# A change to a kernel

A Trainium2 kernel in Tile. Each change is traced through the code before it is run; then its result is given, and at the end why.

## The inputs

From the reference program:

~~~python
D_MODEL = 1024
BATCH = 1
SEQ = 512
DEPTH = 2
N_MIXERS = 2
PLE_DIM = 256
ATT_HEADS = 16
ATT_HEAD_DIM = 64
ATT_WIDTH = ATT_HEADS * ATT_HEAD_DIM
QUERY_BLOCK = 128
REC_HEADS = 8
REC_KEY_DIM = 128
REC_VAL_DIM = 128
REC_WIDTH = REC_HEADS * REC_KEY_DIM
REC_VWIDTH = REC_HEADS * REC_VAL_DIM
CHUNK = 64
N_ATT_LAYERS = (DEPTH + 1) // 2
N_REC_LAYERS = DEPTH // 2
EPS = 1e-6
DEPTH_2 = 1
GRID_W = 64
F32 = jnp.float32
HY_WIDTH = D_MODEL // 4
NA_HEAD_DIM = 64
NA_WIDTH = D_MODEL // 2
NA_HEADS = NA_WIDTH // NA_HEAD_DIM
POOL_WIDTH = D_MODEL // 4
POOL_WINDOWS = (2, 4, 8, 16)
POOL_GROUPS = len(POOL_WINDOWS)
POOL_GROUP_DIM = POOL_WIDTH // POOL_GROUPS
IN_WIDTH = 3 * HY_WIDTH + 3 * NA_WIDTH + POOL_WIDTH
SHORT_CONV = 3
FILTER_EMB = 33
FILTER_BANDS = (FILTER_EMB - 1) // 2
FILTER_HIDDEN = 64
DECAY_FAST = 0.3
DECAY_SLOW = 1.5
DECAY_TARGET = 1e-2
NA_KH_MAX = 8
NA_KW = 16
N_EXPERTS = 16
EC_CAPACITY = 2
EXPERT_FF = 2 * D_MODEL
_drawn_inputs = setup_inputs
def setup_inputs(seed=0):
    out = dict(first_inputs(seed))
    for name, value in second_inputs(seed + 1).items():
        if name != "x":
            out[name + "_2"] = value
    return out
def setup_inputs(seed=0):
    import zlib
    import numpy as np
    out = dict(_drawn_inputs(seed))
    spreads = {}
    factors = {'norm1_g_2': 3.758,
     'hy_short_b_2': 5.734,
     'hy_f_b1_2': 7.269,
     'hy_f_b2_2': 6.978,
     'hy_f_freq_2': 8.0,
     'na_rpb_2': 8.0,
     'mix_norm_g_2': 5.281,
     'norm2_g_2': 6.831,
     'final_g_2': 2.952}
    for name, (base, spread) in spreads.items():
        noise = np.random.default_rng([zlib.crc32(name.encode()), seed]).standard_normal(out[name].shape)
        drawn = base * np.exp(spread * noise) if base else spread * noise
        out[name] = __import__('jax').numpy.asarray(drawn.astype(out[name].dtype))
    for name, factor in factors.items():
        out[name] = (out[name] * factor).astype(out[name].dtype)
    return out
~~~

## The kernel

This version passes the check below. Parts that the changes do not touch are left out, as marked.

~~~python
import itertools
import math
from contextlib import ExitStack
import numpy as np
import concourse.bass as bass
import concourse.tile as tile
from concourse import mybir
F32 = mybir.dt.float32
F32R = mybir.dt.float32r
BF16 = mybir.dt.bfloat16
U8 = mybir.dt.uint8
AF = mybir.ActivationFunctionType
OP = mybir.AluOpType
AX = mybir.AxisListType
PSUM = bass.MemoryType.PSUM
DRAM = bass.MemoryType.DRAM
S = 512
D = 1024
# ... lines 19 to 34 left out
GIX = {n: i for i, n in enumerate(GROUPS)}
NAW = (0, 8, 24, 32)
# ... lines 37 to 40 left out
def prepare(I):
    f = {k: np.ascontiguousarray(np.asarray(v)) for k, v in I.items()}
# ... lines 43 to 67 left out
    for i in range(2):
        mats[f"av{i}"] = wi[:, 2048 + 512 * i:2560 + 512 * i]
# ... lines 70 to 99 left out
    o["tmask"] = np.triu(np.ones((128, 128), np.float32))
# ... lines 101 to 132 left out
    rpb = f["na_rpb_2"][0]
    nab = np.full((8, 3, 8, 16, 8, 32), -1e30, np.float32)
    for n, jj in enumerate((0, 1, 3)):
        for cc in range(16):
            c = 16 * jj + cc
            cs = min(max(c - 8, 0), 48)
            for i in range(16):
# ... lines 140 to 145 stand in the diff
    wr = np.zeros((128, 8, 32), np.float32)
    wr[:, :, :16] = f["w_router_2"][0].reshape(8, 128, 16).transpose(1, 0, 2)
    o["wr"] = wr
    o["fg"] = f["final_g_2"][None]
    o["slots"] = np.tile((np.arange(128) % 64).astype(np.float32), (128, 1))
    o["sel"] = np.tile(np.eye(32, 16, dtype=np.float32), (4, 1))
    o["before"] = np.tril(np.ones((128, 128), np.float32), -1)
    o["cmask"] = np.triu(np.full((128, 128), 1e30, np.float32), 1)
    return o
def void(_):
    return None
class Tiles:
# ... lines 158 to 163 left out
    def __call__(self, n):
        return self.first.pop(n) if n in self.first else self.make(n)
class Kern:
    def __init__(self, ctx, tc, I, dbg=None):
        self.ctx, self.tc, self.nc, self.I, self.dbg = ctx, tc, tc.nc, I, dbg or {}
        nc = self.nc
        self.const = ctx.enter_context(tc.tile_pool(name="const", bufs=1))
        self.H = ctx.enter_context(tc.tile_pool(name="pers", bufs=1)).tile([128, 8, 512], F32, name="H")
        self.dram = ctx.enter_context(tc.tile_pool(name="scratch", bufs=1, space=DRAM))
# ... lines 173 to 175 left out
        nc.scalar.dma_start(out=self.cols, in_=I["cols"])
        self.ident = c.tile([128, 128], F32, name="ident")
        nc.scalar.dma_start(out=self.ident, in_=I["ident"])
        self.identb = c.tile([128, 128], BF16, name="identb")
        nc.gpsimd.tensor_copy(self.identb, self.ident)
        self.ones = c.tile([128, 128], F32, name="ones")
        nc.vector.memset(self.ones, 1.0)
# ... lines 183 to 185 left out
    def consts(self, pool):
        c, nc, I = self.const, self.nc, self.I
        self.wr = c.tile([128, 8, 32], F32, name="wr")
        nc.sync.dma_start(out=self.wr, in_=I["wr"])
        nc.vector.tensor_mul(self.wr, self.wr, self.col("norm2", 0, 8)[:, :, None].to_broadcast([128, 8, 32]))
        self.sel = c.tile([128, 16], F32, name="sel")
        nc.sync.dma_start(out=self.sel, in_=I["sel"])
        self.before = c.tile([128, 128], F32, name="before")
        nc.sync.dma_start(out=self.before, in_=I["before"])
        self.slots = c.tile([128, 128], F32, name="slots")
        nc.sync.dma_start(out=self.slots, in_=I["slots"])
        self.lmask = c.tile([128, 7, 64], U8, name="lmask")
        self.tmask = c.tile([128, 128], U8, name="tmask")
        def to(out, name):
            x = pool.tile([128, 512], F32, name=name, tag="so", bufs=4)[:, :I[name].shape[1]]
            nc.sync.dma_start(out=x, in_=I[name])
# ... lines 202 to 208 left out
    def acc(self, name="acc"):
        return self.ps.tile([128, 512], F32, name=name, tag="acc", bufs=4)
    def sc(self, name="sc"):
        return self.ps.tile([128, 512], F32, name=name, tag="sc", bufs=2)
    def tp(self, name="tp"):
        return self.ps.tile([128, 512], F32, name=name, tag="tp", bufs=1)
    def av(self, name="av"):
        return self.ps.tile([128, 512], F32, name=name, tag="av", bufs=1)
    def idle(self, n, x=None):
        p = self.acc("idle")
        x = self.identb if x is None else x
        for _ in range(n):
            i = self.nc.tensor.matmul(p, x, x[:, None, :].to_broadcast([128, 4, 128]), start=True, stop=True)
# ... lines 222 to 227 left out
    def stream(self, names, between=None, first=None):
        self.seq = []
        for n in names:
            n, steps = n if isinstance(n, tuple) else (n, range(2 if n.startswith("pp") else 4))
            src = self.I["wpp"][int(n[2:])] if n.startswith("pp") else self.I["wg"][GIX[n]]
            self.seq += [(n, i, src[i]) for i in steps]
# ... lines 234 to 240 left out
    def fetch(self, w=None):
# ... lines 242 to 244 left out
        n, i, src = self.seq[self.pos]
        self.pos += 1
        if w is None:
            w = self.wp.tile([128, 2, 512], F32, name="wraw", bufs=2)
            (nc.gpsimd if n.startswith("wo") else nc.sync).dma_start(out=w, in_=src)
        hi = self.wp.tile([128, 2, 512], F32R, name="whi", bufs=self.WBUF)
        lo = self.wp.tile([128, 2, 512], F32R, name="wlo", bufs=self.WBUF)
        with self.tc.high_priority(1000):
            self.last = nc.scalar.activation(hi, w, AF.Copy)
            nc.vector.tensor_sub(lo, w, hi.bitcast(F32))
        self.ready.append((n, i, hi, lo))
    def take(self, name, i):
        n, j, hi, lo = self.ready.pop(0)
# ... lines 258 to 260 left out
    def split_x(self, X, k, src, gain=None):
        nc = self.nc
        hi, lo = X
        if gain is None:
            nc.scalar.activation(hi[:, k, :], src, AF.Copy)
            nc.vector.tensor_sub(lo[:, k, :], src, hi[:, k, :].bitcast(F32))
        else:
            nc.scalar.activation(hi[:, k, :], src, AF.Identity, scale=gain)
            nc.vector.scalar_tensor_tensor(lo[:, k, :], src, gain, hi[:, k, :].bitcast(F32), op0=OP.mult, op1=OP.subtract)
# ... lines 270 to 274 left out
    def group(self, X, name, mode, evac, fill=(), steps=(0, 1, 2, 3), apart=False):
        hi, lo = X
        accs = [self.acc() for _ in range(4)]
        fill = list(fill)
        n, ns = len(fill), len(steps)
        late = []
        for it, kh in enumerate(steps):
            wh, wl = self.take(name, kh)
            for n_ in range(8):
# ... lines 284 to 291 left out
                if last:
                    with self.tc.high_priority():
                        late.append(evac(j, accs[j]))
# ... lines 295 to 302 left out
    def sq_add(self, acc, src, first):
# ... lines 304 to 327 left out
    def silu_from(self, acc, RB, pool, n=3):
# ... lines 329 to 332 left out
        nc.scalar.activation(t, g, AF.Tanh, scale=0.5)
        nc.vector.scalar_tensor_tensor(g, t, 1.0, g, op0=OP.add, op1=OP.mult)
        return g
    def pp_proj(self, l):
        nc = self.nc
        P = tuple(self.big.tile([128, 2, 512], F32R, name=n, bufs=1) for n in ("phi", "plo"))
# ... lines 339 to 343 left out
        for half in range(2):
# ... lines 345 to 351 left out
    def tail(self, l, A, outs, gates, Xn, gain_next, fills=((), (), ())):
# ... lines 353 to 361 left out
        _, RB = self.rinv(sq, D, f"y{l}")
# ... lines 363 to 386 left out
    def open_dense(self):
        tc, ctx = self.tc, self.ctx
        self.np = ctx.enter_context(tc.tile_pool(name="np", bufs=1))
        self.wp = ctx.enter_context(tc.tile_pool(name="wp", bufs=1))
        self.xp = ctx.enter_context(tc.tile_pool(name="xp", bufs=1))
# ... lines 392 to 424 left out
    def fox_body(self, X, sq, fp):
        nc = self.nc
        I = self.I
# ... lines 428 to 431 left out
        def norm():
            nonlocal r, RB
            r, RB = self.rinv(sq[0], D, "x")
        QT, KT_ = {}, {}
# ... lines 436 to 462 left out
        nc.scalar.activation(e, e, AF.Exp, scale=-1.0)
# ... lines 464 to 481 left out
        def unit(b, i):
# ... lines 483 to 491 left out
            for a in range(2):
                sl = slice(a * 64, a * 64 + 64)
                for x, y in ((qh, kh), (qh, kl), (ql, kh)):
                    nc.tensor.matmul(ss[a][:, :n], x[sl, i * 128:n], y[sl, :n], start=y is kh and x is qh, stop=False,
                                     skip_group_check=True)
# ... lines 497 to 507 left out
        def turn(b, i):
# ... lines 509 to 557 left out
    def bound_flag(self):
        nc = self.nc
        with self.tc.tile_pool(name="lbp", bufs=1) as hp:
# ... lines 561 to 567 left out
    def hgrn(self, X, sq, fast):
        A = self.X2()
        with self.tc.tile_pool(name="hgrn", bufs=1) as hp:
# ... lines 571 to 575 left out
    def hgrn_fast(self, X, sq, A, hp):
        nc = self.nc
        aa, bb, nb_ = self.aa, self.bb, self.nbb
        r, RB = self.rinv(sq, D, "u1")
# ... lines 580 to 596 left out
        def decay(h):
# ... lines 598 to 601 left out
            B = b.rearrange("p (n h m) -> p n h m", h=2, m=64)
# ... lines 603 to 623 left out
        def scores(h):
# ... lines 625 to 627 left out
            sc = scs[h % 2]
# ... lines 629 to 650 left out
        def values(h):
            sc = scs[h % 2]
# ... lines 653 to 725 left out
    def hgrn_body(self, X, sq, A, hp):
        nc = self.nc
        aa, bb, nb_ = self.aa, self.bb, self.nbb
        r, RB = self.rinv(sq, D, "u1")
# ... lines 730 to 754 left out
        def head(h):
            q, kk, b = QT[h], KK[h], Bc[h]
            sc = hp.tile([128, 4, 512], F32, name="scT", bufs=1)
# ... lines 758 to 763 left out
            def fold(m, bsrc):
                e = hp.tile([128, 512], F32, name="lev", bufs=3)
                E, B, Q, K = (x.rearrange("p (n h m) -> p n h m", h=2, m=m) for x in (e, bsrc, q, kk))
# ... lines 767 to 772 left out
                elif m >= 64:
                    nc.vector.tensor_sub(E[:, :, 0, :], B[:, :, 0, :], ref)
                    nc.scalar.activation(E[:, :, 0, :], E[:, :, 0, :], AF.Exp, scale=-1.0)
                    nc.scalar.activation(E[:, :, 1, :], B[:, :, 1, :], AF.Exp)
                    nc.vector.tensor_mul(E[:, :, 0, :], E[:, :, 0, :], K[:, :, 0, :])
                else:
                    nc.vector.tensor_sub(e.rearrange("p (n t) -> p n t", n=n), bsrc.rearrange("p (n t) -> p n t", n=n),
                                         B[:, :, 0, m - 1:m].to_broadcast([128, n, 2 * m]))
                    nc.scalar.activation(E[:, :, 0, :], E[:, :, 0, :], AF.Exp, scale=-1.0)
# ... lines 782 to 785 left out
            for i, m in enumerate((64, 32, 16, 8, 4, 2, 1)):
                e, E = fold(m, b)
                if i % 2 == 0:
                    p = self.sc()
                off = (i % 2) * 256
                for j in range(4):
                    rhs = e[:, j * 128:j * 128 + 128].rearrange("p (n h m) -> p n h m", h=2, m=m)[:, :, 1, :]
                    nc.tensor.matmul(p[:, off + j * 64:off + j * 64 + 64], e[:, j * 128:j * 128 + 128], rhs,
                                     start=True, stop=True, skip_group_check=True)
                for j in range(4):
                    nc.vector.copy_predicated(
                        sc[:, j, 0:128].rearrange("p (n h m) -> p n h m", h=2, m=m)[:, :, 1, :],
# ... lines 798 to 801 left out
            for m in (64, 128):
                B = b2.rearrange("p (n h m) -> p n h m", h=2, m=m)
                nc.vector.tensor_add(B[:, :, 1, :], B[:, :, 1, :], B[:, :, 0, m - 1:m].to_broadcast([128, 256 // m, m]))
                e, E = fold(2 * m, b2)
                if m == 64:
                    p = self.sc()
                    for i in range(2):
                        nc.tensor.matmul(p[:, i * 128:i * 128 + 128], E[:, i, 0, :], E[:, i, 1, :],
                                         start=True, stop=True, skip_group_check=True)
                        nc.vector.tensor_copy(sc[:, 2 * i, 128:256], p[:, i * 128:i * 128 + 128])
                else:
                    p = self.sc()
                    for i in range(2):
                        nc.tensor.matmul(p[:, i * 256:i * 256 + 256], e[:, i * 128:i * 128 + 128], e[:, 256:512],
                                         start=True, stop=True, skip_group_check=True)
                        nc.scalar.activation(sc[:, i, 256 - 128 * i:512 - 128 * i], p[:, i * 256:i * 256 + 256], AF.Copy)
            o = self.av("oT")
            inp = INP[h // 4]
            for j in range(4):
                nc.tensor.matmul(o[:, j * 128:], inp[:, j, (h % 4) * 128:(h % 4) * 128 + 128], sc[:, j, :512 - 128 * j],
                                 start=j == 0, stop=j == 3, skip_group_check=True)
            nc.scalar.activation(OT[:, h, :], o, AF.Copy)
            s2 = hp.tile([128, 512], F32, name="s2", tag="lev", bufs=3)
            nc.scalar.activation(s2, o, AF.Square)
            _, rb = self.rinv(s2, 128, "o")
            nc.vector.scalar_tensor_tensor(OT[:, h, :], OT[:, h, :], self.col("onorm"), rb, op0=OP.mult, op1=OP.mult)
        def evg(g):
            def f(j, a):
                b = g * 4 + j
                sg = self.silu_from(a, RB, hp, 2)
# ... lines 832 to 842 left out
    def sin_arg(self, out, p, b, freq, fp):
# ... lines 844 to 846 left out
        nc.vector.tensor_scalar(a, p, b, freq, op0=OP.add, op1=OP.mult)
        nc.vector.tensor_scalar(k, a, 1.0 / (2 * math.pi), MAGIC, op0=OP.mult, op1=OP.add)
        nc.vector.tensor_scalar(k, k, MAGIC, None, op0=OP.subtract)
        for c in (PI2_1, PI2_2, PI2_3):
            nc.vector.scalar_tensor_tensor(a, k, -c, a, op0=OP.mult, op1=OP.add)
        nc.vector.tensor_scalar(a, a, 3.1415925, -3.1415925, op0=OP.min, op1=OP.max)
        nc.scalar.activation(out, a, AF.Sin)
    def filter(self, fp):
        nc, I = self.nc, self.I
# ... lines 856 to 862 left out
        for t, n in ((emb, "emb"), (w1, "fw1"), (w2, "fw2"), (wo, "fwo"), (hsc, "hsc"), (dec, "decay")):
            nc.scalar.dma_start(out=t, in_=I[n])
        nc.scalar.dma_start(out=dft, in_=I["dftf"].rearrange("p a b c f -> p (a b c) f"))
# ... lines 866 to 869 left out
        def layer1():
            p = self.sc()
            nc.tensor.matmul(p[:64], w1, emb, start=True, stop=True)
            self.sin_arg(h1, p[:64], b1, freq, fp)
        def layer2():
            p = self.sc()
            nc.tensor.matmul(p[:64], w2, h1, start=True, stop=True)
            self.sin_arg(h2, p[:64], b2, freq, fp)
        def taps(par, mh):
            p = self.sc()
# ... lines 880 to 882 left out
            nc.vector.tensor_mul(fb, p.rearrange("p (a c) -> p a c", a=2), dec[:, i:i + 1, :].to_broadcast([128, 2, 256]))
# ... lines 884 to 887 left out
        def spectrum(fb):
            pc, ps = self.sc(), self.sc()
            for cs, p, src in ((0, pc, hs), (1, ps, hd)):
                for par in range(2):
                    for mh in range(2):
                        nc.tensor.matmul(p[:, par * 256:par * 256 + 256], T[:, par, cs, mh, fb * 128:fb * 128 + 128],
                                         src[:, 2 * par + mh, :], start=mh == 0, stop=mh == 1, skip_group_check=True)
            o = fp.tile([128, 512], F32, name="o", tag="sk", bufs=1)
            c, cst = hsc[:, fb:fb + 1], 2.0 / 1024.0
            nc.scalar.activation(o[:, 0:256], pc[:, 256:512], AF.Copy, scale=c)
            nc.scalar.activation(o[:, 256:512], ps[:, 256:512], AF.Copy, scale=cst)
            HC, HS = H[:, 2 * fb, :], H[:, 2 * fb + 1, :]
            nc.vector.scalar_tensor_tensor(HC[:, 0:256], pc[:, 0:256], c, o[:, 0:256], op0=OP.mult, op1=OP.add)
            nc.vector.scalar_tensor_tensor(HC[:, 256:512], pc[:, 0:256], c, o[:, 0:256], op0=OP.mult, op1=OP.subtract)
            nc.vector.scalar_tensor_tensor(HS[:, 0:256], ps[:, 0:256], cst, o[:, 256:512], op0=OP.mult, op1=OP.add)
            nc.vector.scalar_tensor_tensor(HS[:, 256:512], ps[:, 0:256], -cst, o[:, 256:512], op0=OP.mult, op1=OP.add)
            if fb == 0:
                p = self.sc()
# ... lines 906 to 912 left out
    def second(self, X, sq):
        with ExitStack() as es:
            sp = es.enter_context(self.tc.tile_pool(name="second", bufs=1))
            return self.mixout(self.second_body(X, sq, sp))
    def second_body(self, X, sq, sp):
        nc, I = self.nc, self.I
        tile_ = Tiles(sp, YN=(128, 4, 512, 1), pt=(128, 512, 2), so=(128, 2, 256, 2), st=(128, 4, 4), nab=(128, 2, 256, 4),
                      k=(128, 512, 3), q=(128, 4, 128, 3), zT=(128, 2, 512, 1), YP=(128, 2, 512, 1))
        r, RB = self.rinv(sq, D, "n1")
        QT, KT_ = {}, {}
        vd = self.dram.tile([512, 512], F32, name="vd")
        vw = self.xp.tile([128, 8, 512], F32, name="vw", tag="xhi", bufs=2)
# ... lines 925 to 927 left out
            return sp.tile([128, 544], F32, name=name, tag="t2", bufs=5)
        def evqk(g):
            def f(j, a):
                b = 2 * g + j % 2
                if j < 2:
                    QT[b] = t = tile_("q")
                    nc.vector.tensor_mul(t.rearrange("p j (r c) -> p r j c", c=16), a.rearrange("p (r j c) -> p r j c", r=8, j=4),
# ... lines 935 to 941 stand in the diff
            nc.scalar.activation(t, a, AF.Copy, scale=r[:, j:j + 1])
            nc.scalar.dma_start(out=vd[j * 128:j * 128 + 128, :], in_=t)
        NB = {}
        def na(b, jp):
            ss = [self.sc(), self.sc()]
            for jj in range(2):
                j = 2 * jp + jj
# ... lines 949 to 955 stand in the diff
                NB[n] = tile_("nab")
                nc.scalar.dma_start(out=NB[n], in_=I["nab"][b, n])
            for a in range(2):
                so = tile_("so")
                st = tile_("st")
                for jj in range(2):
                    nc.vector.tensor_tensor_reduce(so[:, jj, :], NB[jp + jj][:, a, :], ss[a][:, jj * 256:jj * 256 + 256], 1.0,
# ... lines 963 to 969 left out
                t = self.tp("pt")
# ... lines 971 to 974 left out
                nc.scalar.activation(pt, t, AF.Copy)
                hd = 2 * b + a
                for jj in range(2):
                    for hf in range(2):
                        nc.tensor.matmul(o[a * 64:a * 64 + 64, jj * 128:jj * 128 + 128],
                                         vw[:, 2 * (2 * jp + jj) + hf, hd * 64:hd * 64 + 64],
                                         pt[:, jj * 256 + hf * 128:jj * 256 + hf * 128 + 128], start=hf == 0, stop=hf == 1,
                                         skip_group_check=True)
            nc.vector.tensor_copy(YN[:, b, :].rearrange("p (r j c) -> p j r c", r=8, c=16)[:, 2 * jp:2 * jp + 2],
                                  o[:, :256].rearrange("p (j r c) -> p j r c", j=2, c=16))
            if jp == 1:
                self.sq_add(sqn, YN[:, b, :], b == 0)
# ... lines 987 to 995 stand in the diff
        TF, TI = (dft[:, 8 * i:8 * i + 8, :].rearrange("p (a b c) f -> p a b c f", a=2, b=2) for i in range(2))
        x0 = sp.tile([128, 2, 512], F32, name="x0")
        zT = tile_("zT")
        def scaled(a):
            u = t2("hyp")
            nc.vector.memset(u[:, 0:1], 0.0)
            nc.vector.memset(u[:, 513:514], 0.0)
            nc.vector.tensor_mul(u[:, 1:513], a, RB)
            return u
        def conv(out, b, u):
            w = [self.col("sw", t * 6 + b) for t in range(3)]
            nc.scalar.activation(out, u[:, 1:513], AF.Identity, bias=self.col("sb", b), scale=w[1])
            nc.vector.scalar_tensor_tensor(out, u[:, 0:512], w[0], out, op0=OP.mult, op1=OP.add)
            nc.vector.scalar_tensor_tensor(out, u[:, 2:514], w[2], out, op0=OP.mult, op1=OP.add)
# ... lines 1010 to 1021 left out
        nc.scalar.dma_start(out=PW, in_=I["poolw"])
        sqp = self.np.tile([128, 512], F32, name="sqp", tag="sqacc", bufs=3)
        def evp(j, a):
# ... lines 1025 to 1030 left out
            nc.vector.tensor_mul(u[:, 16:528], a, RB)
            return lambda: pool(j - 2, u)
        def pool(b, u):
            ic = tile_("nab").rearrange("p a k -> p (a k)")
            nc.scalar.dma_start(out=ic, in_=I["icnt"][:, b, :])
# ... lines 1036 to 1048 left out
            p = self.sc()
# ... lines 1050 to 1053 left out
        Y = sp.tile([128, 8, 256], F32, name="Y")
        YV = Y.rearrange("p (a b c) f -> p a b c f", a=2, b=2)
        YH = zT
        sqh = self.sq_begin("hy")
        def zt(i):
            t = self.tp("zt")
# ... lines 1060 to 1062 left out
            nc.scalar.activation(Zn[:, :, i * 128:i * 128 + 128], t.rearrange("p (t c) -> p t c", t=4), AF.Copy)
        def spectrum(fb):
# ... lines 1065 to 1067 left out
            pc, ps = self.sc("Zc"), self.sc("Zs")
            for cs, p in ((0, pc), (1, ps)):
                for par in range(2):
                    for mh in range(2):
                        nc.tensor.matmul(p[:, par * 256:par * 256 + 256], TF[:, par, cs, mh, fb * 128:fb * 128 + 128],
                                         Zn[:, 2 * par + mh, :], start=mh == 0, stop=mh == 1, skip_group_check=True)
            o, P, Q, B = (t2(n)[:, :512] for n in ("zo", "zP", "zQ", "zB"))
            lo, up = slice(0, 256), slice(256, 512)
            V = nc.vector
            nc.scalar.activation(o[:, lo], pc[:, up], AF.Copy)
            nc.scalar.activation(o[:, up], ps[:, up], AF.Copy)
            V.tensor_add(P[:, lo], pc[:, lo], o[:, lo])
            V.tensor_sub(P[:, up], pc[:, lo], o[:, lo])
# ... lines 1081 to 1086 left out
            V.tensor_mul(o, P, HC)
# ... lines 1088 to 1097 left out
            V.tensor_mul(P, P, HS)
# ... lines 1099 to 1102 left out
            V.tensor_add(P, P, Q)
            V.tensor_sub(Sn[0], P[:, lo], P[:, up])
            V.tensor_add(Sn[1], P[:, lo], P[:, up])
# ... lines 1106 to 1108 left out
        def inverse(cb):
            p = self.sc("yh")
            for par in range(2):
                n = 0
                for fb in (1, 0):
                    for cs in range(2):
                        nc.tensor.matmul(p[:, par * 256:par * 256 + 256], YV[:, par, cs, fb, cb * 128:cb * 128 + 128],
                                         TI[:, par, cs, fb, :], start=n == 0, stop=n == 3, skip_group_check=True)
                        n += 1
            nc.vector.scalar_tensor_tensor(YH[:, cb, :].rearrange("c (m a) -> c a m", a=2), zT[:, cb, :].rearrange("c (m a) -> c a m", a=2),
                                           self.col("skip", cb), p.rearrange("c (a m) -> c a m", a=2), op0=OP.mult, op1=OP.add)
            nc.vector.tensor_mul(YH[:, cb, :], YH[:, cb, :], x0[:, cb, :])
            self.sq_add(sqh, YH[:, cb, :], cb == 0)
        def normed(y, n, sqs, name):
            _, rb = self.rinv(sqs, n * 128, name)
            for i in range(n):
                nc.vector.tensor_mul(y[:, i, :], y[:, i, :], rb)
        def into(M, at, y, part):
            for i in range(2):
                self.split_x(M, at + i, y[:, i, :], self.col("mix", part + i))
# ... lines 1129 to 1145 left out
        _, rb = self.rinv(sqn, 512, "na")
        return MA, MB, YN, rb
    def logits(self, lg, b):
        a = 32 * (b % 4)
        self.nc.tensor.matmul(lg[a:a + 32, :], self.wr[:, b, :], self.h[:, b, :], start=b < 4, stop=b >= 4, skip_group_check=True)
    def mixout(self, M):
# ... lines 1152 to 1154 left out
        lg = self.tp("lg")
        sq = self.sq_begin("x5")
        nrm = self.av("nrm")
# ... lines 1158 to 1171 left out
        def summed(t, first, last):
            for i in range(4):
                nc.tensor.matmul(nrm[:, i:i + 1], t[:, i * 128:i * 128 + 128], self.ones[:, :1], start=first and i == 0,
                                 stop=last and i == 3, skip_group_check=True)
# ... lines 1176 to 1210 left out
            mp = es.enter_context(self.tc.tile_pool(name="moe", bufs=1, reuse_waits="tile"))
            self.moe_body(R, out, mp)
    WB = 9
    PARTS = 0, 2, 1, 3
    FIRST = "w8", "w7", "w6", "w5", "w4", "w2", "w3", "ZH", "w0", "w1", "t"
    def moe_body(self, R, out, mp):
        nc, I = self.nc, self.I
        h = self.h
        lg, nrm = R
        V = nc.vector
        SEQ = [(n, i) for i in self.PARTS for n in ("mg", "mu")] + [("md", i) for i in range(4)]
        NSEQ = len(SEQ)
        W = {}
        ring = [n for n in self.FIRST if n[0] == "w"]
        turn = itertools.chain(self.FIRST, itertools.cycle(ring))
        early = {}
        def wtile():
            n = next(turn)
            if n == "t":
                return self.H.rearrange("p a c -> p (a c)")
            t = tile_(n)
            if n == "ZH":
                early["ZH"] = t
            return t
        def load(e, i):
            n, i = SEQ[i]
            W[e, n, i] = w = wtile()
            src = I[n]
            if (e, n) == (15, "md"):
                t = i // 2
                for r in range(2):
# ... lines 1242 to 1248 stand in the diff
        def preload(e, k0, k1):
            for i in range(k0, k1):
                load(e, i)
        def junk(name="junk"):
            return mp.tile([128, 512], F32, name=name, tag="junk", bufs=2)
        tile_ = Tiles(mp, ss=(128, 3, 4), xt=(128, 8, 64, 2), oh=(128, 4, 64, 2), ZH=(128, 4096, 1), res=(128, 4, 1024, 1),
                      **{f"w{i}": (128, 4096, 1) for i in range(self.WB)}, rtok=(128, 4, 1), rs=(128, 4, 1), aff=(128, 4, 16, 1),
                      mx=(128, 4, 1), cnt=(128, 3, 4, 2), rank=(128, 4, 3), fin=(128, 4, 4, 1))
        res = tile_("res")
        preload(0, 0, len(self.FIRST) - 1)
        lt = junk("lt")
        nc.scalar.activation(lt, lg, AF.Copy)
        r, mx, rs = tile_("rtok"), tile_("mx"), tile_("rs")
        nc.scalar.activation(rs, nrm[:, :4], AF.Sqrt, bias=self.eps, scale=1.0 / D)
        warm = tile_("ss")
        nc.scalar.activation(warm[:, 0:1], rs[:, 0:1], AF.Exp, scale=-1.0)
        V.reciprocal(r, rs)
        aff = tile_("aff")
        p = self.tp("lgT")
        for i in range(4):
            routed = nc.tensor.matmul(p[:, i * 16:i * 16 + 16], lt[:, i * 128:i * 128 + 128], self.sel, start=i == 0, stop=i == 3,
                                      skip_group_check=True)
        p = p[:, :64].rearrange("p (i e) -> p i e", i=4)
        V.tensor_reduce(mx, p, AX.X, OP.max)
        V.tensor_sub(aff, p, mx[:, :, None].to_broadcast([128, 4, 16]))
        V.tensor_mul(aff, aff, r[:, :, None].to_broadcast([128, 4, 16]))
        ex = nc.scalar.activation(aff, aff, AF.Exp)
        V.tensor_reduce(mx, aff, AX.X, OP.add)
        V.reciprocal(mx, mx)
        V.tensor_mul(aff, aff, mx[:, :, None].to_broadcast([128, 4, 16]))
        RANK = {}
        def rank(e):
            bc = self.tp("bc")
            for i in range(4):
                last = nc.tensor.transpose(bc[:, i * 128:i * 128 + 128], aff[:, i, e:e + 1].to_broadcast([128, 128]), self.ident)
# ... lines 1284 to 1286 left out
            for i in range(4):
                a = aff[:, i, e:e + 1]
                n = 128 * i
                V.tensor_scalar(jk[:, n:], bc[:, n:], a, 0.0, op0=OP.is_gt, op1=OP.add, accum_out=c[:, 0, i:i + 1])
                V.scalar_tensor_tensor(jk[:, n:n + 128], bc[:, n:n + 128], a, self.before, op0=OP.is_equal, op1=OP.mult,
                                       accum_out=c[:, 1, i:i + 1])
                if i:
                    V.tensor_scalar(jk[:, :n], bc[:, :n], a, 0.0, op0=OP.is_ge, op1=OP.add, accum_out=c[:, 2, i:i + 1])
            k = RANK[e] = tile_("rank")
            V.tensor_reduce(k, c.rearrange("p a i -> p i a"), AX.X, OP.add)
            return last
        XT = {}
        def gather(e):
# ... lines 1300 to 1304 left out
            Q = [self.sc("gx") for _ in range(2)]
            def rows(w, i):
                for t in range(2):
                    nc.tensor.matmul(Q[w][t * 64:t * 64 + 64, :256], oh[:, i, :], rv[:, i, t, w], start=i == 0, stop=i == 3,
                                     skip_group_check=True)
            def turn(w):
                xg = junk("xg")
                V.tensor_copy(xg[:, :256], Q[w][:, :256])
                q = self.sc("xgT")
# ... lines 1314 to 1316 left out
                V.tensor_mul(xt.rearrange("p (t w k) c -> p w k t c", t=2, w=2)[:, w],
                             q[:, :256].rearrange("p (k t c) -> p k t c", k=2, t=2),
                             self.col("norm2b", 0, 8).rearrange("p (t w k) -> p w k t", t=2, w=2)[:, w, :, :, None]
                             .to_broadcast([128, 2, 2, 64]))
            for n in range(8):
                rows(n // 4, n % 4)
                if n == 5:
                    turn(0)
            turn(1)
        OHT, Z = {}, [early["ZH"][:, :2048]]
        HH = early["ZH"][:, 2048:]
        def scat_mat(e):
            og = Z[0][:, 512:1024].rearrange("p (i c) -> p i c", i=4)
            for i in range(4):
                V.tensor_scalar(og[:, i, :], self.slots, RANK[e][:, i:i + 1], aff[:, i, e:e + 1], op0=OP.is_equal, op1=OP.mult)
            q = self.tp("ogT")
            for i in range(4):
                nc.tensor.transpose(q[:, i * 128:i * 128 + 128], og[:, i, :], self.ident)
            OHT[e] = t = Z[0][:, 1024 + 512 * (e % 2):1536 + 512 * (e % 2)]
            nc.scalar.activation(t, q, AF.Copy)
        YY = {}
        def up(e):
            G = [self.acc("g0"), self.acc("g1")]
            U = [self.acc("u0"), self.acc("u1")]
            xt = XT.pop(e)
            first = 4 if e < 15 else 0
            for at, (i, (n, A)) in enumerate(itertools.product(self.PARTS, (("mg", G), ("mu", U)))):
                w = W.pop((e, n, i))
                for k in range(2):
                    for b in range(2):
                        for t in range(2):
                            c = k * 2048 + t * 1024 + b * 512
                            mm = nc.tensor.matmul(A[b][t * 64:t * 64 + 64, :], xt[:, 2 * i + k, :], w[:, c:c + 512],
                                                  start=at < 2 and k == 0, stop=at > 5 and k == 1, skip_group_check=True)
                with self.tc.issue_after(mm.ins):
                    if e and first <= at < first + 4:
# ... lines 1353 to 1360 stand in the diff
                nc.scalar.activation(g, G[b], AF.Silu)
                V.tensor_mul(hh[:, b * 512:b * 512 + 512], g, U[b])
            if e < 15:
                with self.tc.issue_after(mm.ins):
# ... lines 1365 to 1375 stand in the diff
            for i in range(4):
                w = W.pop((e, "md", i)).rearrange("p (k d) -> p k d", k=4)
                for k in range(4):
                    kk = 4 * i + k
                    for t in range(2):
                        nc.tensor.matmul(Y[t * 64:t * 64 + 64, :], hT[:, i % 2 * 4 + k, i // 2, :], w[:, k, t * 512:t * 512 + 512],
# ... lines 1382 to 1388 stand in the diff
        def scatter(e, i):
            for t in range(2):
                q = self.sc("st")
                sl = slice(t * 64, t * 64 + 64)
                nc.tensor.matmul(q, OHT[e][sl, i * 128:i * 128 + 128], YY[e][sl, :], start=True, stop=True)
                V.tensor_add(total[:, i, t * 512:t * 512 + 512], total[:, i, t * 512:t * 512 + 512], q)
        def resid(i):
            for hf in range(2):
                q = self.acc("xt")
                for k in range(4):
                    nc.tensor.transpose(q[:, k * 128:k * 128 + 128], h[:, hf * 4 + k, i * 128:i * 128 + 128], self.ident)
                nc.scalar.activation(res[:, i, hf * 512:hf * 512 + 512], q, AF.Copy)
# ... lines 1401 to 1404 left out
            i = rank(0)
        with self.tc.issue_after(i.ins):
            for i in range(1, 4):
                resid(i)
            self.idle(self.IDLE[2])
        gather(0)
        preload(0, len(self.FIRST) - 1, len(self.FIRST))
# ... lines 1412 to 1469 stand in the diff
                nc.sync.dma_start(out=out[384:512, 512:], in_=w[:, 512:1024])
            else:
                nc.sync.dma_start(out=out[i * 128:i * 128 + 128, :], in_=w[:, :1024])
S_FOX = ["aq0", "ak0", "av0", "aq1", "av1", "ak1", "ag0", "ag1"]
S_T0 = ["ao0", "ao1", "pp0", "pg00", "pg01"]
S_REC = ["rf0", "rq0", "ri0", "rf1", "rq1", "ri1", "rg0", "rg1"]
S_T1 = ["ro0", "ro1", "pp1", "pg10", "pg11"]
S_SEC = ["nv", "hz", "hp", "qk0", "qk1"] + [(f"wo{g}", st) for st in ((3, 0), (1, 2)) for g in range(2)]
def build(ctx, tc, I, out, dbg=None):
    K = Kern(ctx, tc, I, dbg)
    nc = K.nc
    def whole(fast):
        with ExitStack() as es:
            K.np = es.enter_context(tc.tile_pool(name="np", bufs=1))
            K.wp = es.enter_context(tc.tile_pool(name="wp", bufs=1))
            K.xp = es.enter_context(tc.tile_pool(name="xp", bufs=1))
# ... lines 1486 to 1488 left out
            nc.scalar.dma_start(out=K.h, in_=I["xT"])
# ... lines 1490 to 1503 left out
def kernel(**inputs):
# ... lines 1505 to 1508 left out
    I = {n: nc.dram_tensor(n, a.shape, mybir.dt.from_np(a.dtype), kind="ExternalInput").ap() for n, a in arrays.items()}
    out = nc.dram_tensor("out_0_dram", (S, D), F32, kind="ExternalOutput").ap()
    with tile.TileContext(nc) as tc:
        with ExitStack() as ctx:
            build(ctx, tc, I, out)
    r = run_bass_kernel_spmd(nc, [arrays], core_ids=[0])
    return r.results[0]["out_0_dram"].reshape(1, S, D)
~~~

## The check

Each version is built for the chip and then run in the instruction-level simulator with its race detector on. The run must end, and the outputs must be finite and agree with the reference within bounds. A version can fail by a data race, a semaphore race, a deadlock, NaN or inf, wrong values, a read of memory that it has not written, or a refusal by the build. The simulator fills memory that was never written with NaN and refuses most reads of bytes that still belong to an earlier tile. Tile gives a tile its slot at its first write; tiles of one tag take their slots in the order in which the code first writes them, while other ready work may be reordered; a deadlock over slots is found when the kernel is built.

## Change 1, to the kernel above

~~~diff
--- before.py
+++ after.py
@@ -140,6 +140,7 @@
                 ck = cs + i
                 for r in range(8):
                     nab[:, n, r, cc, :, ck - NAW[jj]] = rpb[:, 7 - r:15 - r, ck - c + 15]
+    nab = nab.swapaxes(-1, -2)
     o["nab"] = np.ascontiguousarray(nab.reshape(4, 2, 3, 128, 256).transpose(0, 2, 3, 1, 4))
     for n, a in (("mg", "w_gate_2"), ("mu", "w_up_2"), ("md", "w_down_2")):
         o[n] = f[a][0]
@@ -935,7 +936,8 @@
                                          RB.rearrange("p (r j c) -> p r j c", r=8, j=4))
                 else:
                     KT_[b] = t = tile_("k")
-                    nc.vector.scalar_tensor_tensor(t, a, -0.125, RB, op0=OP.mult, op1=OP.mult)
+                    nc.vector.scalar_tensor_tensor(t.rearrange("p (c r) -> p r c", r=8), a.rearrange("p (r c) -> p r c", r=8), -0.125,
+                                                   RB.rearrange("p (r c) -> p r c", r=8), op0=OP.mult, op1=OP.mult)
             return f
         def evv(j, a):
             t = t2("vt")[:, :512]
@@ -949,7 +951,7 @@
                 for a in range(2):
                     sl = slice(a * 64, a * 64 + 64)
                     nc.tensor.matmul(ss[a][:, jj * 256:jj * 256 + 256], QT[b][sl, j, :],
-                                     KT_[b].rearrange("p (r c) -> p r c", c=64)[sl, :, NAW[j]:NAW[j] + 32],
+                                     KT_[b][sl, NAW[j] * 8:NAW[j] * 8 + 256],
                                      start=True, stop=True, skip_group_check=True)
             o = self.av("oN")
             for n in range(3) if jp == 0 else ():
@@ -987,9 +989,9 @@
         self.group(X, "nv", "N", evv)
         for j in range(4):
             for hf in range(2):
-                nc.scalar.dma_start(out=vw[:, 2 * j + hf, :],
-                                    in_=bass.AP(tensor=vd.tensor, offset=vd.offset + (hf * 256 + NAW[j]) * 512,
-                                                ap=[[64 * 512, 4], [512, 32], [1, 512]]))
+                nc.gpsimd.dma_start(out=vw[:, 2 * j + hf, :],
+                                    in_=bass.AP(tensor=vd.tensor, offset=vd.offset + (hf * 16 + NAW[j]) * 512,
+                                                ap=[[512, 16], [64 * 512, 8], [1, 512]]))
         dft = self.xp.tile([128, 16, 256], F32, name="dft2", tag="xlo", bufs=2)
         for i, n in enumerate(("dftf", "dfti")):
             nc.scalar.dma_start(out=dft[:, 8 * i:8 * i + 8, :], in_=I[n].rearrange("p a b c f -> p (a b c) f"))
@@ -1242,7 +1244,13 @@
                     for kh in range(2):
                         nc.sync.dma_start(out=w.rearrange("p (r a k d) -> p r a k d", r=2, a=2, k=2)[:, r, kh],
                                           in_=bass.AP(tensor=src.tensor, ap=[[4096, 128], [1024, 2], [1, 512]],
-                                                      offset=src.offset + (e * 2048 + (i % 2 * 2 + r) * 512 + kh * 2) * 1024 + t * 512))
+                                                      offset=src.offset + (e * 2048 + (i % 2 + r * 2) * 512 + kh * 2) * 1024 + t * 512))
+                return
+            if e == 15 and i == self.PARTS[-1]:
+                for k in range(2):
+                    nc.sync.dma_start(out=w[:, k * 2048:k * 2048 + 2048],
+                                      in_=bass.AP(tensor=src.tensor, ap=[[4096, 128], [1, 2048]],
+                                                  offset=src.offset + (e * 4 + i) * 128 * 4096 + k * 2048))
                 return
             nc.sync.dma_start(out=w, in_=bass.AP(tensor=src.tensor, ap=[[4096, 128], [1, 4096]],
                                                  offset=src.offset + (e * 4 + i) * 128 * 4096))
@@ -1353,8 +1361,12 @@
                         scatter(e - 1, at - first)
                     if at == 4 and e < 15:
                         rank(e + 1)
-                    if at >= 6 and e == 15:
-                        base(at - 6, self.sc())
+                    if e == 14 and 4 < at < 7:
+                        gains(at - 5)
+                    if e == 15 and at > 3:
+                        if at == 4:
+                            scat_mat(e)
+                        base(at - 4, (self.sc, self.sc, self.av, self.tp)[at - 4]("base"))
             hh, hT = HH[:, :1024], HH[:, 1024:].rearrange("p (k t c) -> p k t c", k=8, t=2)
             for b in range(2):
                 g = junk("gs")
@@ -1365,11 +1377,12 @@
                     gather(e + 1)
             hv = hh.rearrange("c (b p k) -> c b k p", b=2, k=4)
             for hf in range(2):
-                q = self.tp("hT")
+                q = self.tp("hT") if e < 15 else self.acc("hT")
                 for k in range(4):
                     nc.tensor.transpose(q[:, k * 128:k * 128 + 128], hv[:, hf, k, :], self.ident)
                 V.tensor_copy(hT[:, hf * 4:hf * 4 + 4], q.rearrange("p (k t c) -> p k t c", k=4, t=2))
-            scat_mat(e)
+            if e < 15:
+                scat_mat(e)
             return hT
         def down(e, hT):
             Y = self.av("y")
@@ -1382,7 +1395,11 @@
                                          start=kk == 0, stop=kk == 15, skip_group_check=True)
             YY[e] = y = Z[0][:, :512]
             nc.scalar.activation(y, Y, AF.Copy)
-        P = {}
+        P, FG = {}, []
+        def gains(t):
+            fg, q = FG[0], self.sc("fg")
+            nc.tensor.matmul(q, self.ones[0:1, :], fg[0:1, 1024 + t * 512:1536 + t * 512], start=True, stop=True)
+            nc.scalar.activation(fg[:, t * 512:t * 512 + 512], q, AF.Copy)
         def base(i, p):
             P[i] = p
             nc.tensor.matmul(p, self.ident, total[:, i, 512:], start=True, stop=False, skip_group_check=True)
@@ -1412,58 +1429,59 @@
         total = None
         for e in range(15):
             preload(e, len(self.FIRST) if e == 0 else 0, NSEQ)
+            if e == 14:
+                FG.append(wtile())
+                nc.sync.dma_start(out=FG[0][0:1, 1024:2048], in_=I["fg"])
             down(e, up(e))
             if e == 0:
                 total = self.H.rearrange("p (a b) c -> p a (b c)", a=4)
                 for i in range(4):
                     nc.scalar.activation(total[:, i, :], res[:, i, :], AF.Copy)
         e = 15
-        preload(e, 0, 8)
-        fg = wtile()
-        nc.sync.dma_start(out=fg[:, :1024], in_=I["fg"].to_broadcast([128, 1024]))
-        preload(e, 8, NSEQ)
+        preload(e, 0, NSEQ)
         hT = up(e)
+        fg = FG[0]
         fin, wo = tile_("fin"), wtile()
         wo = [wo[:, i * 1024:i * 1024 + 1024] for i in range(4)]
         nc.scalar.activation(fin[:, 0, 0:1], hT[:, 0, 0, 0:1], AF.Square)
         nc.scalar.activation(fin[:, 0, 0:1], fin[:, 0, 0:1], AF.Sqrt)
-        def half(t, Y, y):
-            for r in range(4):
-                w = W[e, "md", t * 2 + r // 2].rearrange("p (r k d) -> p r k d", r=2, k=4)[:, r % 2]
-                for k in range(4):
-                    m = k % 2 * 64
-                    nc.tensor.matmul(Y[m:m + 64, :], hT[:, r % 2 * 4 + k, r // 2, :], w[:, k, :], start=r == 0 and k < 2,
-                                     stop=r == 3 and k > 1, skip_group_check=True)
-            nc.scalar.activation(y[:, :256], Y[:, :256], AF.Copy)
-            V.tensor_copy(y[:, 256:], Y[:, 256:])
+        def quarter(t, n, Y):
+            w = W[e, "md", t * 2 + n // 2].rearrange("p (r k d) -> p r k d", r=2, k=4)[:, n % 2]
+            for k in range(4):
+                m = k % 2 * 64
+                nc.tensor.matmul(Y[m:m + 64, :], hT[:, n // 2 * 4 + k, n % 2, :], w[:, k, :], start=n == 0 and k < 2,
+                                 stop=n == 3 and k > 1, skip_group_check=True)
         def add(i, p, y, start):
             nc.tensor.matmul(p, OHT[e][:, i * 128:i * 128 + 128], y, start=start, stop=True, skip_group_check=True)
         def sums(i, t, z):
             nc.scalar.activation(junk(), z, AF.Square, accum_out=fin[:, i, t:t + 1])
         y = Z[0][:, :512], Z[0][:, 1024:1536]
-        Y = [self.av("y"), self.tp("y")]
-        base(2, self.acc())
-        base(3, self.acc())
-        half(0, Y[0], y[0])
+        Y = [self.acc("y") for _ in range(2)]
+        for n in range(4):
+            quarter(0, n, Y[0])
+        nc.scalar.activation(y[0], Y[0], AF.Copy)
+        quarter(1, 0, Y[1])
+        p = [self.acc() for _ in range(2)]
         for i in range(4):
-            p, z = self.acc(), total[:, i, :512]
-            add(i, p, y[0], True)
-            V.tensor_add(z, z, p)
+            z = total[:, i, :512]
+            add(i, p[i % 2], y[0], True)
+            V.tensor_add(z, z, p[i % 2])
             sums(i, 0, z)
             V.tensor_mul(wo[i][:, :512], z, fg[:, :512])
             V.tensor_scalar(fin[:, i, 2:3], fin[:, i, 0:1], 1.0 / D, EPS, op0=OP.mult, op1=OP.add)
-        half(1, Y[1], y[1])
+        for n in range(1, 4):
+            quarter(1, n, Y[1])
+        nc.scalar.activation(y[1], Y[1], AF.Copy)
         for i in range(4):
             add(i, P[i], y[1], False)
             sums(i, 1, P[i])
             f, w = fin[:, i, 3:4], wo[i]
             nc.scalar.activation(f, fin[:, i, 1:2], AF.Sqrt, bias=fin[:, i, 2:3], scale=1.0 / D)
             V.reciprocal(f, f)
-            if i % 2:
-                nc.scalar.activation(w[:, :512], w[:, :512], AF.Copy, scale=f)
+            if i < 3:
+                nc.gpsimd.tensor_mul(w[:, :512], w[:, :512], f.to_broadcast([128, 512]))
             else:
                 V.tensor_scalar(w[:, :512], w[:, :512], f, None, op0=OP.mult)
-            if i == 3:
                 nc.sync.dma_start(out=out[384:512, :512], in_=w[:, :512])
             V.scalar_tensor_tensor(w[:, 512:1024], P[i], f, fg[:, 512:1024], op0=OP.mult, op1=OP.mult)
             if i == 3:
~~~

### Trace

1. The hunks in order.
- `prepare`: `nab` swaps its last two axes, (r, cc, kr, kc) to (r, cc, kc, kr).
- `evqk`: K tile written in (c r) order by a strided `scalar_tensor_tensor`.
- `na`: key operand becomes a contiguous slice of 256 columns.
- `vw` loads: queue moves to gpsimd, order becomes 16 columns × 8 rows, offset `hf*16`.
- `load`: expert 15 `md` row blocks change from `i%2*2+r` to `i%2+r*2`; last part of expert 15 gate/up loads in two halves.
- `up`: `gains` in expert 14; `scat_mat(15)` and four `base` calls move inside `up(15)`, in sc, sc, av, tp.
- `hT`: acc tag for expert 15. `scat_mat` after it only for e < 15.
- New `FG`, `gains`; one-row `fg` load; tail rewritten as `quarter`, with acc tiles, gpsimd `tensor_mul`.

2. Neighbourhood layout. `nab` has shape (8,3,8,16,8,32); the assignment indexes n, r, cc, then all of axis 4, then ck. Axis 4 has 8 key rows, axis 5 has 32 key columns. After the swap the flat key index is kc*8+kr, 256 in all, and `reshape(4,2,3,128,256)` still fits. The K tile: `t.rearrange("p (c r) -> p r c", r=8)` gives c=64, t[c*8+r] = a[r*64+c]. Slice `NAW[j]*8 : +256` takes c from NAW[j] to NAW[j]+31: for j=3, 256 to 512, in bounds. The order kc*8+kr matches. The operand starts are in `sl` partitions as before.

3. V rows. Token = r*64+c in `vd`, row length 512. Key index within half hf is kc' in 16 columns, r in 8: offset row hf*16+NAW[j], ap [512,16],[64*512,8],[1,512], so partition = kc'*8+r. `pt` half hf holds transposed keys hf*128..+127, i.e. kc from hf*16. They agree. For j=3, hf=1: row 48, up to 63 + 448 = 511, in bounds. Does `[16,8,512]` match a `[128,512]` destination? The old source was `[4,32,512]` against the same destination, with the same 65536 elements; only the split differs. A gpsimd DMA without cast is legal, and the order against the scalar stores to `vd` comes from the dependency tracking of the DRAM tile, `vd` being a pool tile; the raw AP names `vd.tensor` exactly as before.

4. Expert 15 `md` layout. Before: W tile i=2t+ih, r: row block ih*2+r. In `half`, r' in 0..3 used tile t*2+r'//2, slot r'%2, so row block r', with hT[:, r'%2*4+k, r'//2]. Check against the ordinary down: tile i, w[p,k,:] is row i*512+p*4+k, matched with hT[:, i%2*4+k, i//2]. So row block B needs hT[(B%2)*4+k, B//2]. After: tile t*2+n//2, slot n%2, block n//2 + (n%2)*2. B%2 = n//2, B//2 = n%2. `quarter` uses `hT[:, n // 2 * 4 + k, n % 2, :]`, which agrees. Blocks visited 0, 2, 1, 3: all four. The view in the load `(r a k d)` with kh: partition rows p*4 + kh*2 + a; slot (r, kh) with a, d. This view string is "p (r a k d)", indexed `[:, r, kh]`, so the second axis is taken as kh and the next as a; offset kh*2, step 1024 for a. Layout r, k=kh*2+a: right as before.

5. Accumulation in `quarter`. k even goes to partitions 0–63, k odd to 64–127; starts at n=0,k=0 and k=1. The two halves are different quadrants, so each start clears its own. Stops at n=3, k 2 and 3. Later OHT (128 partitions, contraction over both halves) sums them: slots are `arange % 64`, duplicating across halves. So y rows 0–63 plus rows 64–127 sum to the correct value for each slot. Fine, and unchanged in meaning.

6. The split load for i == PARTS[-1] = 3, e == 15. It catches mg, mu with i=3; does it catch md with i=3? The md branch returns first, `(e, n) == (15, "md")`. Two halves of 2048 columns tile 4096; the source offset adds k*2048. Row length matches. `w[:, k*2048:...]`, and the reader slices c = k*2048+...; covered.

7. Ring slots. Order of wtile calls before: expert 15's 8 gate/up, fg, 4 md, wo. After: fg requested after expert 14's 12 loads, then 12, then wo. Nine ring names, bufs 1. Call fg is position x; expert 15 takes x+1..x+8 for gate/up, then md 0..3 at x+9..x+12. With nine buffers, x+9 ≡ x: md0 lands on the slot of `fg`! Does `fg` live to the end: `fg = FG[0]` is read in the tail as `fg[:, :512]` after md0 is loaded. Exact check: is the cycle period 9? FIRST holds w8,w7,w6,w5,w4,w2,w3,w0,w1 and WB=9, so `ring` has 9 names. The 't' entry: FIRST position 11, handed out once at SEQ index 10 of expert 0, before the cycle; `preload(0, 10, 11)`. Then cycling calls run from expert 0 index 11 on.
Number of cycle calls before fg: expert 0 has 12 total, 11 from FIRST, but FIRST's ZH counts as a buffer for an weight too. 1 + 14*12 = 169 calls, so fg is cycle index 169, 169 mod 9 = 7, name w0. Expert 15 takes 170..181; index 178 mod 9 = 7, also w0, being md0 (170+8).

8. What follows from that collision? A tile of tag w0 requested at index 178, its first write being the md0 DMA. It must wait for the release of the `fg` tile, which follows all its accessors, and these include `V.tensor_mul(wo[i][:, :512], z, fg[:, :512])` and the last `scalar_tensor_tensor` with `fg[:, 512:1024]`. Those depend on y[1] and P, which depend on `quarter(1, ...)`, and z on `quarter(0, 0, ...)`, which reads W[15,"md",0], the very w0 tile. So md0's load waits on fg's last read, which waits on md0's matmul: a cycle. Could SEQ length differ?

9. Test of that count. `SEQ = [... for i in PARTS for n in ("mg","mu")] + [("md", i) for i in range(4)]`: 8 + 4 = 12. `preload(e, 0, NSEQ)` calls `load` 12 times, each calling `wtile()` once. `WB = 9`, one buffer per name by `w{i}: (128, 4096, 1)`. Do `Tiles` shapes end with bufs? `ZH=(128, 4096, 1)`, `xt=(128, 8, 64, 2)` used as `[:, 2*i+k, :]` with 8×64: last entry is the buffer count, so 1 per w. The space confirms it: 9×16 KiB = 144 KiB, plus ZH 16 and res 16, which leaves no room for a doubled tag within about 208 KiB usable.

10. Does the old order survive the same count? fg at index 177 (after 8 gate/up), md 178..181, wo 182, 182−177 = 5 < 9, so no reuse of fg. Before the change fg was safe; after, span from 169 to wo at 182 is 13 > 9. Does anything return fg's slot or skip it? `turn` is `itertools.chain(self.FIRST, itertools.cycle(ring))`, a blind cycle. Does `Tiles.__call__` divert? Its `first.pop` serves a name once; later calls go to `self.make(n)`, whose body is left out. The pool has `reuse_waits="tile"`, whose meaning is left out too; it names how reuse waits, and neither of its plausible readings removes the overlap of lifetimes.

11. Could the diff leave a line that changes the cycle? Nothing printed alters `ring` or `WB`. Lines 158–163, the `make` of `Tiles`, stand unseen; were one name able to hold two buffers, space would forbid it by step 9.

12. Remaining places. PSUM for expert 15: sc, sc, av, tp hold P until the end. `scat_mat(15)` takes tp at at==4, then `base(3, tp)` at at==7: order fine. `scatter(14)` has `first = 0` for e=15, so its sc uses end at at 3, before base at 4. hT takes acc, where G and U hold all four until `hh`; Y takes two more and p two more after: each predecessor is released by evacuation. `gains` writes `fg[:, 512:...]` from row 0 at 1024–2047, distinct columns. K=1 matmul on ones[0:1] is legal. gpsimd `tensor_mul` uses SBUF only.

13. scat_mat(15) writes Z columns 512–1023 and 1536–2047; y[1] at 1024–1535 overwrites OHT[14] after scatter(14) is done. OK.

14. Weighing: layouts agree and PSUM fits, but `fg` (cycle index 169) and expert 15's md0 (index 178) share w0 with one buffer, and fg's last reads depend on md0's product. This holds on every schedule; the forecast is a deadlock over slots found at build.

Verdict before the run: it deadlocks (chance of passing: 4 in 100).

### Result

The version deadlocked.

~~~text
DeadlockException: Deadlock detected!
Tile w0_11162 (needed by I-11163, InstDMACopy from kernel.py::1245) is waiting for a slot of tag 'w0' (without tag= or offset=, a tile's tag is its name) of pool 'moe' (bufs=1); all of that tag's slots are held by w0_10925.
If the tiles on a line above must be live at the same time, raise bufs= for their tag or give some of them another tag.
  line 1529, in kernel: with tile.TileContext(nc) as tc:
~~~

## Trying a fix

Steps 7 and 8 found this: tile w0_11162, wanted by I-11163 at line 1245, is expert 15's md0, and w0_10925, which holds the one buffer, is `fg`. The repair discards that name at index 178, leaving `fg` early and the pool unchanged.

~~~diff
--- before.py
+++ after.py
@@ -1439,5 +1439,7 @@
                     nc.scalar.activation(total[:, i, :], res[:, i, :], AF.Copy)
         e = 15
-        preload(e, 0, NSEQ)
+        preload(e, 0, 8)
+        next(turn)
+        preload(e, 8, NSEQ)
         hT = up(e)
         fg = FG[0]
~~~

After eight loads the cycle stands at w0, which is dropped. The md tiles take w1, w8, w7 and w6, and `wo` takes w5; each waits only for gate or up weights read inside `up(15)`. Nothing later asks for w0, and space is unchanged. What remains is a second fault that the deadlock hid, in the tail's PSUM tiles or the new layouts; both agree when recounted, so a pass is likely. Chance of passing: 82 in 100.

The patched version passed the check.

The run confirms that dropping one `w0` request ends the deadlock and that the rest of the change passes the check with it; the patched version was not run on a chip. The patch cures the fault: no tile takes the name of `fg` while `fg` is in use. It gives up no part of the change: `fg` keeps its early place, and eight names serve expert 15. The literal `8` is the ring's nine names less one, so it must change with the ring or with the place where `fg` is requested. No hunk was tested alone.

## Why change 1 failed

The deciding rule is that one slot serves one live tile; it comes from the message's `bufs=1` and the counts in `Tiles`. Before the change, `fg` was requested after expert 15's eight gate and up loads, and only the four `md` tiles and `wo` followed. Five requests on a ring of nine names never came back to the name of `fg`.

On a chip. The build stops while the instructions are being ordered, so no program exists and nothing reaches a chip.

The trace in hindsight. Step 7 decided it: its 169, 178 and `w0` recount correctly, and step 8 follows the cycle; the message and the patched version's pass agree with both. Step 12 is false where it says "`gains` writes `fg[:, 512:...]`": `gains(0)` and `gains(1)` write columns 0 to 1023 together, still apart from the row at 1024 to 2047. Step 1's "four `base` calls move inside `up(15)`" is off as well: `base(0)` and `base(1)` already stood there, and only two calls came in from the tail. `scat_mat(15)` also stood in `up` already, after `hT`, and only moved to an earlier place in it.

Step 9's "which leaves no room for a doubled tag" does not follow from its terms: 144 + 16 + 16 = 176 KiB, and 16 more is 192, under 208. Adding `H` (16), `xt` (4) and `junk` (4) makes 216, so the conclusion holds. Steps 9 and 11 rested on the left-out body of `Tiles`, and step 10 on a guess about `reuse_waits`; `bufs=1` in the message settles the count.

To carry over. When a long-lived tile comes from a rotating ring of single-buffer names, count the later requests made before its last use; if they reach the ring length, check whether any use of it waits, directly or through other tiles, on the tile that wraps onto its name.
